# A change to a kernel

A Trainium2 kernel in raw Bass for eight cores. Each change is traced through the code before it is run; then its result is given, and at the end why.

## The inputs

From the reference program:

~~~python
D_MODEL = 1024
BATCH = 8
SEQ = 8192
DEPTH = 1
HEAD_DIM = 64
N_Q_HEADS = 8
N_KV_HEADS = 2
GQA_GROUP = N_Q_HEADS // N_KV_HEADS
D_ATTN = N_Q_HEADS * HEAD_DIM
D_KV = N_KV_HEADS * HEAD_DIM
D_CONV = D_MODEL - D_ATTN
D_MIX = D_ATTN + D_CONV
D_IN = D_ATTN + 2 * D_KV + 3 * D_CONV
WINDOW = 128
BLOCK = 128
CONV_WIDTH = 3
D_FF = 2816
ROPE_THETA = 10000.0
EPS = 1e-6
N_MOD = 6
def setup_inputs(seed: int = 0) -> dict:
    key = jax.random.key(seed)
    ks = jax.random.split(key, 20)
    f32 = jnp.float32
    nrm = lambda k, shape, scale: (jax.random.normal(k, shape, f32) * scale)
    gain = lambda k, shape: 1.0 + 0.05 * jax.random.normal(k, shape, f32)
    L = DEPTH
    return {
        "x": jax.random.normal(ks[0], (BATCH, SEQ, D_MODEL), f32),
        "c": jax.random.normal(ks[1], (BATCH, D_MODEL), f32),
        "positions": jnp.arange(SEQ, dtype=jnp.int32)[None, :]
                     + jax.random.randint(ks[2], (BATCH, 1), 0, 4096, dtype=jnp.int32),
        "ada_w": nrm(ks[3], (L, D_MODEL, N_MOD * D_MODEL), 0.5 * D_MODEL ** -0.5),
        "ada_b": nrm(ks[4], (L, N_MOD * D_MODEL), 0.02),
        "norm1_g": gain(ks[5], (L, D_MODEL)),
        "w_in": nrm(ks[6], (L, D_MODEL, D_IN), D_MODEL ** -0.5),
        "b_in": nrm(ks[7], (L, D_IN), 0.02),
        "conv_w": nrm(ks[8], (L, CONV_WIDTH, D_CONV), CONV_WIDTH ** -0.5),
        "attn_sinks": nrm(ks[9], (L, N_Q_HEADS), 0.5),
        "out_norm_attn_g": gain(ks[10], (L, D_ATTN)),
        "out_norm_conv_g": gain(ks[11], (L, D_CONV)),
        "w_o": nrm(ks[12], (L, D_MIX, D_MODEL), D_MIX ** -0.5),
        "norm2_g": gain(ks[13], (L, D_MODEL)),
        "w_up": nrm(ks[14], (L, D_MODEL, 2 * D_FF), D_MODEL ** -0.5),
        "ffn_conv_w": nrm(ks[15], (L, CONV_WIDTH, D_FF), CONV_WIDTH ** -0.5),
        "ffn_conv_b": nrm(ks[16], (L, D_FF), 0.02),
        "w_down": nrm(ks[17], (L, D_FF, D_MODEL), D_FF ** -0.5),
        "final_norm_g": gain(ks[18], (D_MODEL,)),
    }
~~~

## The kernel

This version passes the check below. Parts that the changes do not touch are left out, as marked.

~~~python
import math
from contextlib import ExitStack
import numpy as np
import concourse.bass as bass
import concourse.mybir as mybir
from concourse.bass_utils import run_bass_kernel_spmd
F32 = mybir.dt.float32
BF16 = mybir.dt.bfloat16
I32 = mybir.dt.int32
AF = mybir.ActivationFunctionType
ALU = mybir.AluOpType
D = 1024
DFF = 2816
NJ = DFF // 128
T = 512
EPS = 1e-6
C1 = 6.28125
C2 = 2 * math.pi - 6.28125
NWI = 2
NWU = 3
NWD = 8
A_KIND = ["q", "q", "q", "q", "k"] + ["xs", "gb", "gc"] * 4
DELTA = 0.10
MSPAN = 0.84
def staged(n, names, cost):
    for t in range(n + len(names) - 1):
        for s in range(len(names) - 1, -1, -1):
            if 0 <= t - s < n:
                yield names[s], t - s
        yield None, cost
def mixer_order(c):
# ... lines 32 to 38 left out
    yield None, 2.0
    yield "rstd1", 0
    yield None, 2.0
    yield from staged(4, ["xn1", "tr1", "ev1"], 2.5)
    yield from staged(21, ["win", "win_ev"], 2.2)
    yield from staged(5, ["rope_mm", "rope_ev"], 1.8)
    yield "css", 0
# ... lines 46 to 51 left out
    yield None, 2.0
    yield "rstd2", 0
    yield None, 2.0
    yield from staged(4, ["xn2", "tr2", "ev2"], 2.5)
def ffn_order(c):
    yield from staged(NJ, ["up", "conv", "gate"], 4.3)
    for ph in range(2):
        for j in range(NJ):
            yield "dn", ph * NJ + j
            yield None, 1.1
        for tt in range(4):
            yield "dn_ev", ph * 4 + tt
            if tt % 2 == 1:
                yield None, 1.0
    yield "sq3", 0
    yield None, 1.0
    yield "rstd3", 0
    yield None, 1.0
    for hf in range(2):
        yield "fin", hf
        yield None, 1.0
def schedule(NCH):
# ... lines 74 to 76 left out
    TF = sum(i for n, i in ffn_order(0) if n is None)
    TM = sum(i for n, i in mixer_order(0) if n is None)
# ... lines 79 to 101 left out
def score_tiles(c, qb):
    kbs = (["prev"] if c * 4 + qb > 0 else []) + ["cur"]
    return [(g, kb) for g in range(2) for kb in kbs]
def psum_uses(order):
    count = [0] * 8
    uses = {}
    def use(key, bank):
        uses[key] = (bank, count[bank])
        count[bank] += 1
# ... lines 111 to 115 left out
    for n, c, i in order:
# ... lines 117 to 130 left out
        elif n in ("atr", "wo"):
            use((n, c, i), 5 + i % 2)
        elif n == "tr2":
            use((n, c, i), [4, 7, 5, 6][i])
        elif n == "up":
            use(("gate", c, i), 2 * (i % 2))
            use(("val", c, i), 2 * (i % 2) + 1)
        elif n == "dn" and i % NJ == 0:
            for tt in range(4):
                use(("dn", c, (i // NJ) * 4 + tt), tt)
    return uses
def build_nc(S):
    NCH = S // T
    nc = bass.Bass("TRN2", target_bir_lowering=False)
    order = schedule(NCH)
    uses = psum_uses(order)
    def din(name, shape, dt=F32):
        return nc.dram_tensor(name, shape, dt, kind="ExternalInput").ap()
    x_d = din("x", [S, D])
# ... lines 150 to 172 left out
    out_d = nc.dram_tensor("out", [S, D], F32, kind="ExternalOutput").ap()
    ws_bf = nc.dram_tensor("ws_bf", [9 + NJ, 128, 8 * 256], BF16, kind="Internal").ap()
    wdn_bf = nc.dram_tensor("wdn_bf", [DFF, D], BF16, kind="Internal").ap()
    with ExitStack() as stack:
        def sb(name, shape, dt=F32):
            return stack.enter_context(nc.sbuf_tensor("sb_" + name, shape, dt))
        def sem(name):
            return stack.enter_context(nc.semaphore(name))
        ps = [stack.enter_context(nc.psum_tensor(f"ps{i}", [128, 512], F32)) for i in range(8)]
        psb = [p[:].bitcast(BF16) for p in ps]
        xin = [sb(f"xin{i}", [128, 4, D]) for i in range(2)]
        xn = [sb(f"xn{i}", [128, D], BF16) for i in range(2)]
        hTm = sb("hTm", [128, 8, T], BF16)
        hTf = sb("hTf", [128, 8, T], BF16)
        wsi = [sb(f"wsi{i}", [128, 8, 256], BF16) for i in range(NWI)]
        wsu = [sb(f"wsu{i}", [128, 8, 256], BF16) for i in range(NWU)]
        wdn = [sb(f"wdn{i}", [128, 512], BF16) for i in range(NWD)]
# ... lines 190 to 196 left out
        t1 = sb("t1", [128, T])
        t2 = sb("t2", [128, T])
        Vaug = [sb(f"Vaug{s}", [128, 4, 2, 65], BF16) for s in range(2)]
        maskb = [sb(f"maskb{i}", [128, T], BF16) for i in range(2)]
        pT = [sb(f"pT{i}", [128, T], BF16) for i in range(8)]
        yat = sb("yat", [128, 512])
        ynb = [sb(f"ynb{i}", [128, 512], BF16) for i in range(2)]
        xs_sb = [sb(f"xs_sb{i}", [128, T]) for i in range(2)]
        ub = [sb(f"ub{i}", [128, T + 2]) for i in range(2)]
        ucar = sb("ucar", [128, 4, 2])
        cbuf = [sb(f"cbuf{i}", [128, T]) for i in range(2)]
        ysq = [sb(f"ysq{i}", [128, T], BF16) for i in range(4)]
        ang, kf, rr, absr = xs_sb[0], xs_sb[1], cbuf[0], cbuf[1]
        yT = sb("yT", [128, 8, T], BF16)
        a1b = [sb(f"a1b{i}", [128, T]) for i in range(2)]
        fT = sb("fT", [128, NJ, T], BF16)
        gcar = sb("gcar", [128, NJ, 2])
        stt_ = sb("stt_", [128, 24])
        rs_v = sb("rs_v", [128, 24])
        rs_y = sb("rs_y", [128, 24])
        expo = sb("expo", [128, 8])
# ... lines 218 to 244 left out
        gcat = sb("gcat", [128, 8])
        fcw = sb("fcw", [128, NJ * 3])
        fcb = sb("fcb", [128, NJ])
        gfin_b = sb("gfin_b", [128, D])
        cst_f = a1b[0]
        ident_b = sb("ident_b", [128, 128], BF16)
        rperm_b = sb("rperm_b", [128, 128], BF16)
# ... lines 252 to 256 left out
        ps_full = [sem(f"ps{b}_full") for b in range(8)]
        ps_free = [sem(f"ps{b}_free") for b in range(8)]
# ... lines 259 to 263 left out
        d_wds = [sem(f"d_wdown_in{i}") for i in range(2)]
        d_wdo = [sem(f"d_wdown_out{i}") for i in range(2)]
        d_x = [[sem(f"d_x{i}{h}") for h in range(2)] for i in range(2)]
        d_out = [[sem(f"d_out{i}{h}") for h in range(2)] for i in range(2)]
        d_pos = sem("d_pos")
        d_wi = [sem(f"d_wsi{i}") for i in range(NWI)]
        d_wu = [sem(f"d_wsu{i}") for i in range(NWU)]
        d_wd = [sem(f"d_wdn{i}") for i in range(NWD)]
# ... lines 272 to 282 left out
        s_xn = sem("dve_xn")
        s_c0 = sem("act_conv0")
        s_ysq = sem("act_ysq")
        s_qk = sem("dve_qk")
        s_ynb = sem("dve_ynb")
        s_a1 = sem("act_a1")
        s_silu = sem("act_silu")
        s_wd = sem("pe_wdn")
        s_fin = sem("dve_fin")
        s_rstd = [sem(f"pool_rstd{w}") for w in range(3)]
        s_rsa = sem("pool_rstd_attn")
        v_seq = sem("dve_seq")
# ... lines 295 to 297 left out
        def freed(key):
            b, n = uses[key]
            return ps_free[b], n + 1
        def filled(key):
            b, n = uses[key]
            return ps_full[b], n + 1
        block = stack.enter_context(nc.Block())
        @block.tensor
        def _(e):
            def start_use(key):
                b, n = uses[key]
                if n > 0:
                    e.wait_ge(ps_free[b], n)
                return ps[b], psb[b], ps_full[b]
            e.wait_ge(s_const, 2)
            colv = {0: 0, 1: 1, 3: 2, 4: 3}
            for v in range(6):
                s = v % 2
                e.wait_ge(d_ada[s], 16 * (v // 2 + 1))
                if v in colv:
                    for oc in range(8):
                        col = colv[v] * 8 + oc
                        for kc in range(8):
                            ins = e.matmul(ps[0][:, col:col + 1], lhsT=adasb[s][:, kc, oc * 128:(oc + 1) * 128],
                                           rhs=ca_bf[:, kc:kc + 1], start=kc == 0, stop=kc == 7)
                    ins.then_inc(s_adaread if v < 4 else ps_full[0], 1)
                else:
                    for h in range(2):
                        p, _, full = start_use(("g", 0 if v == 2 else 1, h))
                        for kc in range(8):
                            ins = e.matmul(p[:, :], lhsT=ca_rep[:, kc, :], rhs=adasb[s][:, kc, h * 512:(h + 1) * 512],
                                           start=kc == 0, stop=kc == 7)
                        ins.then_inc(full, 1)
            for n, c, i in order:
                sK = c % 2
                if n in ("tr1", "tr2"):
                    m = (2 * c + (n == "tr2")) * 4 + i
                    e.wait_ge(s_xn, m + 1)
                    _, pb, full = start_use((n, c, i))
                    for kc in range(8):
                        ins = e.transpose(pb[:, kc * 128:(kc + 1) * 128], xn[i % 2][:, kc * 128:(kc + 1) * 128], ident_b[:])
                    ins.then_inc(full, 1)
                elif n == "win":
                    k = c * 9 + min(i // 2, 8)
# ... lines 342 to 344 left out
                    if i == 0:
                        e.wait_ge(*freed(("tr1", c, 3)))
                    p, _, full = start_use((n, c, i))
                    for kc in range(8):
# ... lines 349 to 405 left out
                elif n == "wo":
# ... lines 407 to 413 left out
                    for kc in range(8):
                        ins = e.matmul(p[:, :], lhsT=yT[:, kc, tt * 128:(tt + 1) * 128], rhs=Wo_sb[:, kc, h * 512:(h + 1) * 512],
                                       start=kc == 0, stop=kc == 7)
                    ins.then_inc(full, 1)
                elif n == "up":
                    k = c * NJ + i
                    e.wait_ge(d_wu[k % NWU], 16 * (k // NWU + 1))
                    if i == 0:
                        for tt in range(4):
                            e.wait_ge(*freed(("tr2", c, tt)))
                    for what, off in (("gate", 0), ("val", 128)):
                        p, _, full = start_use((what, c, i))
                        for kc in range(8):
                            ins = e.matmul(p[:, :], lhsT=wsu[k % NWU][:, kc, off:off + 128], rhs=hTf[:, kc, :],
                                           start=kc == 0, stop=kc == 7)
                        ins.then_inc(full, 1)
                elif n == "dn":
                    ph, j = divmod(i, NJ)
                    k = (c * 2 + ph) * NJ + j
                    e.wait_ge(d_wd[k % NWD], 16 * (k // NWD + 1))
                    if ph == 0:
                        e.wait_ge(*freed(("val", c, j)))
                    for tt in range(4):
                        if j == 0:
                            start_use(("dn", c, ph * 4 + tt))
                        ins = e.matmul(ps[tt][:, :], lhsT=fT[:, j, tt * 128:(tt + 1) * 128], rhs=wdn[k % NWD][:, :],
                                       start=j == 0, stop=j == NJ - 1)
                        if j == NJ - 1:
                            ins.then_inc(ps_full[tt], 1)
                    if j < NJ - 1:
                        ins.then_inc(s_wd, 1)
        @block.scalar
        def _(e):
            na = 0
            e.wait_ge(d_small, 18 * 16)
            e.activation(out=ca[:], in_=ccol[:], func=AF.Silu).then_inc(s_ca, 1)
            e.activation(out=esink[:], in_=sinks_b[:], func=AF.Exp).then_inc(s_ca, 1)
            for n, c, i in order:
                slot = c % 2
                if n == "trig":
# ... lines 454 to 457 left out
                    na += 1
                    e.activation(out=absr[:], in_=rr[:], func=AF.Abs).then_inc(a_seq, 1)
                    e.wait_ge(a_seq, na)
                    e.activation(out=cosT[:], in_=absr[:], func=AF.Sin, bias=halfpi[:, 0:1], scale=-1.0).then_inc(s_trig, 1)
                elif n == "sq1":
                    e.wait_ge(s_trig, c + 1)
                    for tt in range(4):
                        if tt % 2 == 0:
                            e.wait_ge(d_x[slot][tt // 2], 16 * (c // 2 + 1))
                        if 8 * c + tt > 0:
                            e.wait_ge(s_sq, 8 * c + tt)
                        e.activation(out=junk_m, in_=xin[slot][:, tt, :], func=AF.Square, scale=1.0 / 32,
# ... lines 470 to 480 left out
                elif n == "sq3":
                    for tt in range(4):
                        e.wait_ge(*freed(("dn", c, tt)))
                        e.wait_ge(*freed(("dn", c, 4 + tt)))
                        if tt == 0:
                            e.wait_ge(*freed(("val", c, NJ - 1)))
                        else:
                            e.wait_ge(s_sq3, 4 * c + tt)
                        e.activation(out=junk_f, in_=xin[slot][:, tt, :], func=AF.Square, scale=1.0 / 32,
                                     accum_out=stt_[:, 8 + tt:9 + tt]).then_inc(s_sq3, 1)
                elif n in ("ev1", "ev2"):
# ... lines 492 to 494 left out
                    key = ("tr1" if n == "ev1" else "tr2", c, i)
                    b, _ = uses[key]
                    e.wait_ge(*filled(key))
                    for kc in range(8):
                        ins = e.activation(out=hT[:, kc, i * 128:(i + 1) * 128], in_=psb[b][:, kc * 128:(kc + 1) * 128],
                                           func=AF.Identity, bias=sh[:, kc:kc + 1], scale=ac[:, kc:kc + 1])
                    ins.then_inc(ps_free[b], 1)
                elif n == "win_ev" and i < 17:
                    key = ("win", c, i)
# ... lines 504 to 506 left out
                    if kind in ("q", "k"):
                        e.wait_ge(*filled(key))
                        e.activation(out=qkraw[:, i, :], in_=ps[b][:, :], func=AF.Identity,
                                     bias=bcol[:, i:i + 1]).then_inc(ps_free[b], 1)
                    elif kind == "xs":
                        e.wait_ge(*filled(key))
# ... lines 513 to 520 left out
                    else:
                        e.wait_ge(*freed(key))
                        e.activation(out=ysq[cc][:], in_=yT[:, 4 + cc, :], func=AF.Square).then_inc(s_ysq, 1)
                elif n == "sc":
                    for k in range(len(score_tiles(c, i))):
                        key = ("sc", c, i * 4 + k)
                        b, _ = uses[key]
                        e.wait_ge(*filled(key))
                        e.activation(out=pT[(i * 4 + k) % 8][:], in_=ps[b][:, :], func=AF.Exp,
                                     scale=0.125).then_inc(ps_free[b], 1)
                elif n == "anorm":
                    e.wait_ge(*freed(("pv", c, 2 * i + 1)))
# ... lines 533 to 537 left out
                elif n == "aev":
                    key = ("atr", c, i)
                    b, _ = uses[key]
                    e.wait_ge(*filled(key))
                    e.activation(out=yT[:, 0:4, i * 128:(i + 1) * 128],
                                 in_=psb[b][:, 0:512].rearrange("p (k t) -> p k t", k=4),
                                 func=AF.Copy).then_inc(ps_free[b], 1)
                elif n == "conv":
                    k = c * NJ + i
                    key = ("gate", c, i)
                    b, _ = uses[key]
                    e.wait_ge(*filled(key))
                    if i >= 2:
                        e.wait_ge(*freed(("val", c, i - 2)))
                    elif c > 0 and i == 1:
                        e.wait_ge(s_sq3, 4 * c)
                    e.activation(out=a1b[i % 2][:], in_=ps[b][:, :], func=AF.Identity, bias=fcb[:, i:i + 1],
                                 scale=fcw[:, i * 3 + 2:i * 3 + 3]).then_inc(s_a1, 1)
                elif n == "gate":
                    e.wait_ge(*freed(("gate", c, i)))
                    e.activation(out=a1b[i % 2][:], in_=a1b[i % 2][:], func=AF.Silu).then_inc(s_silu, 1)
        @block.vector
        def _(e):
            nv = 0
# ... lines 562 to 570 left out
            e.memset(expo[:, 0:4], -0.5)
            e.memset(expo[:, 4:8], 0.5)
            e.memset(ucar[:].rearrange("p a b -> p (a b)"), 0.0)
            e.memset(gcar[:].rearrange("p a b -> p (a b)"), 0.0)
            for s in range(2):
                e.memset(Vaug[s][:].rearrange("p a b c -> p (a b c)"), 1.0)
                for g in range(2):
# ... lines 578 to 581 left out
            for gi in range(2):
                for h in range(2):
                    b, _ = uses[("g", gi, h)]
                    e.wait_ge(*filled(("g", gi, h)))
                    e.tensor_tensor(out=g_b[gi][:, h * 512:(h + 1) * 512], in0=ps[b][:, :],
                                    in1=g_b[gi][:, h * 512:(h + 1) * 512], op=ALU.add).then_inc(ps_free[b], 1)
# ... lines 588 to 613 left out
            for n, c, i in order:
# ... lines 615 to 630 left out
                elif n == "rope_b":
                    e.wait_ge(v_seq, nv)
                    e.scalar_tensor_tensor(out=rr[:], in0=kf[:], scalar=-C1, in1=ang[:], op0=ALU.mult, op1=ALU.add).then_inc(v_seq, 1)
                    e.wait_ge(v_seq, nv + 1)
                    e.scalar_tensor_tensor(out=rr[:], in0=kf[:], scalar=-C2, in1=rr[:], op0=ALU.mult, op1=ALU.add).then_inc(v_seq, 1)
                    e.wait_ge(v_seq, nv + 2)
                    nv += 2
                    e.tensor_scalar(out=rr[:], in0=rr[:], scalar1=3.1415925, scalar2=-3.1415925, op0=ALU.min,
                                    op1=ALU.max).then_inc(s_rr, 1)
                elif n in ("xn1", "xn2"):
                    w = int(n == "xn2")
                    m = (2 * c + w) * 4 + i
                    if i == 0:
                        e.wait_ge(s_rstd[w], c + 1)
                    if m >= 2:
                        cm, wm, tm = (m - 2) // 8, (m - 2) // 4 % 2, (m - 2) % 4
                        e.wait_ge(*filled(("tr2" if wm else "tr1", cm, tm)))
                    e.tensor_scalar(out=xn[i % 2][:], in0=xin[slot][:, i, :], scalar1=rs_y[:, 4 * w + i:4 * w + i + 1],
                                    scalar2=None, op0=ALU.mult).then_inc(s_xn, 1)
                elif n == "win_ev" and i >= 17:
                    key = ("win", c, i)
                    b, _ = uses[key]
                    e.wait_ge(*filled(key))
                    e.tensor_tensor(out=Vaug[sK][:, i - 17, :, 0:64], in0=ps[b][:, 0:128].rearrange("p (g d) -> p g d", g=2),
                                    in1=bv_b[:].rearrange("p (g d) -> p g d", g=2), op=ALU.add).then_inc(ps_free[b], 1)
                elif n == "win_ev" and A_KIND[i] == "gb":
                    key = ("win", c, i)
# ... lines 658 to 732 left out
                elif n == "ayn":
# ... lines 734 to 738 left out
                    e.tensor_scalar(out=ynb[i % 2][:], in0=yat[:], scalar1=rs_y[:, 12 + i:13 + i],
                                    scalar2=rc_i[:, i:i + 1], op0=ALU.mult, op1=ALU.mult).then_inc(s_ynb, 1)
                elif n == "wo_ev":
                    tt, h = divmod(i, 2)
                    key = ("wo", c, i)
                    b, _ = uses[key]
                    e.wait_ge(*filled(key))
                    xc = xin[slot][:, tt, h * 512:(h + 1) * 512]
                    e.scalar_tensor_tensor(out=xc, in0=ps[b][:, :], scalar=rs_y[:, 16 + tt:17 + tt], in1=xc,
                                           op0=ALU.mult, op1=ALU.add).then_inc(ps_free[b], 1)
                elif n == "conv":
                    b, _ = uses[("gate", c, i)]
                    a1 = a1b[i % 2]
                    w0 = fcw[:, i * 3:i * 3 + 1]
                    w1 = fcw[:, i * 3 + 1:i * 3 + 2]
                    e.wait_ge(s_a1, c * NJ + i + 1)
                    e.scalar_tensor_tensor(out=a1[:, 1:T], in0=ps[b][:, 0:T - 1], scalar=w1, in1=a1[:, 1:T],
                                           op0=ALU.mult, op1=ALU.add).then_inc(v_seq, 1)
                    e.wait_ge(v_seq, nv + 1)
                    e.scalar_tensor_tensor(out=a1[:, 2:T], in0=ps[b][:, 0:T - 2], scalar=w0, in1=a1[:, 2:T],
                                           op0=ALU.mult, op1=ALU.add).then_inc(v_seq, 1)
                    e.wait_ge(v_seq, nv + 2)
                    e.scalar_tensor_tensor(out=a1[:, 0:2], in0=gcar[:, i, 0:2], scalar=w0, in1=a1[:, 0:2],
                                           op0=ALU.mult, op1=ALU.add).then_inc(v_seq, 1)
                    e.wait_ge(v_seq, nv + 3)
                    e.scalar_tensor_tensor(out=a1[:, 0:1], in0=gcar[:, i, 1:2], scalar=w1, in1=a1[:, 0:1],
                                           op0=ALU.mult, op1=ALU.add).then_inc(v_seq, 1)
                    nv += 4
                    e.wait_ge(v_seq, nv)
                    e.tensor_copy(out=gcar[:, i, :], in_=ps[b][:, T - 2:T]).then_inc(ps_free[b], 1)
                elif n == "gate":
                    b, _ = uses[("val", c, i)]
                    e.wait_ge(s_silu, c * NJ + i + 1)
                    e.wait_ge(*filled(("val", c, i)))
                    if c == 0 and i == 0:
                        for s in range(2):
                            e.wait_ge(d_wdo[s], 16 * (NJ // 2))
                    e.tensor_tensor(out=fT[:, i, :], in0=a1b[i % 2][:], in1=ps[b][:, :], op=ALU.mult).then_inc(ps_free[b], 1)
                elif n == "dn_ev":
                    ph, tt = divmod(i, 4)
                    e.wait_ge(*filled(("dn", c, i)))
                    xc = xin[slot][:, tt, ph * 512:(ph + 1) * 512]
                    e.tensor_tensor(out=xc, in0=xc, in1=ps[tt][:, :], op=ALU.add).then_inc(ps_free[tt], 1)
                elif n == "fin":
                    e.wait_ge(s_rstd[2], c + 1)
                    for tt in (i * 2, i * 2 + 1):
                        e.scalar_tensor_tensor(out=xin[slot][:, tt, :], in0=xin[slot][:, tt, :], scalar=rs_y[:, 8 + tt:9 + tt],
                                               in1=gfin_b[:], op0=ALU.mult, op1=ALU.mult).then_inc(s_fin, 1)
        @block.gpsimd
        def _(e):
            np_ = 0
            def add_eps(cols, src, np_):
                e.tensor_scalar(out=rs_v[:, cols], in0=src, scalar1=EPS, scalar2=None, op0=ALU.add).then_inc(p_seq, 1)
                e.wait_ge(p_seq, np_ + 1)
                return np_ + 1
            def load_x(c, half):
                t0 = c * T + half * 256
                e.dma_start(out=xin[c % 2][:, half * 2:half * 2 + 2, :],
                            in_=x_d[t0:t0 + 256, :].rearrange("(t p) d -> p t d", p=128)).then_inc(d_x[c % 2][half], 16)
            def load_pos(c):
                e.dma_start(out=posi[:], in_=pos_d[0:1, c * T:(c + 1) * T].partition_broadcast(128)).then_inc(d_pos, 16)
            def ada_piece(v):
                e.dma_start(out=adasb[v % 2], in_=adaw_d[:, v * D:(v + 1) * D].rearrange("(k p) n -> p k n", p=128)
                            ).then_inc(d_ada[v % 2], 16)
# ... lines 803 to 821 left out
            if NCH > 1:
                e.wait_ge(*filled(("g", 1, 1)))
                for half in range(2):
                    load_x(1, half)
            e.wait_ge(s_const, 2)
            for n, c, i in order:
                if n == "trig" and c + 1 < NCH:
                    e.wait_ge(s_rr, c + 1)
                    load_pos(c + 1)
                elif n in ("rstd1", "rstd2", "rstd3"):
                    w = int(n[-1]) - 1
                    if w < 2:
                        e.wait_ge(s_sq, 8 * c + 4 * w + 4)
                        if c > 0:
                            e.wait_ge(s_xn, 8 * (c - 1) + 4 * w + 4)
                    else:
                        e.wait_ge(s_sq3, 4 * (c + 1))
# ... lines 839 to 854 left out
                elif n == "fin":
                    t0 = c * T + i * 256
                    e.wait_ge(s_fin, 4 * c + 2 * (i + 1))
                    e.dma_start(out=out_d[t0:t0 + 256, :].rearrange("(t p) d -> p t d", p=128),
                                in_=xin[c % 2][:, i * 2:(i + 1) * 2, :]).then_inc(d_out[c % 2][i], 16)
                    if c + 2 < NCH:
                        e.wait_ge(d_out[c % 2][i], 16 * (c // 2 + 1))
                        load_x(c + 2, i)
            for s in range(2):
                for h in range(2):
                    if NCH > s:
                        e.wait_ge(d_out[s][h], 16 * ((NCH - s + 1) // 2))
        @block.sync
        def _(e):
            def small(dst, src):
                e.dma_start(out=dst, in_=src).then_inc(d_small, 16)
# ... lines 871 to 903 left out
            def load_wi(k):
                c, p = divmod(k, 9)
                if c == 0:
                    e.wait_ge(d_cwi[p // 3], 16)
                if k >= NWI:
                    c0, p0 = divmod(k - NWI, 9)
                    e.wait_ge(*filled(("win", c0, 20 if p0 == 8 else 2 * p0 + 1)))
                e.dma_start(out=wsi[k % NWI][:], in_=ws_bf[p].rearrange("p (k n) -> p k n", k=8)).then_inc(d_wi[k % NWI], 16)
            def load_wu(k):
                c, j = divmod(k, NJ)
                if c == 0:
                    e.wait_ge(d_cwu[j // 4], 16)
                if k >= NWU:
                    e.wait_ge(*filled(("val", *divmod(k - NWU, NJ))))
                e.dma_start(out=wsu[k % NWU][:], in_=ws_bf[9 + j].rearrange("p (k n) -> p k n", k=8)).then_inc(d_wu[k % NWU], 16)
            def load_wd(k):
                cp, j = divmod(k, NJ)
                c, ph = divmod(cp, 2)
                if k >= NWD:
                    cp0, j0 = divmod(k - NWD, NJ)
                    if j0 < NJ - 1:
                        e.wait_ge(s_wd, cp0 * (NJ - 1) + j0 + 1)
                    else:
                        e.wait_ge(*filled(("dn", cp0 // 2, cp0 % 2 * 4 + 3)))
                e.dma_start(out=wdn[k % NWD][:], in_=wdn_bf[j * 128:(j + 1) * 128, ph * 512:(ph + 1) * 512]
                            ).then_inc(d_wd[k % NWD], 16)
            for s in range(2):
                e.wait_ge(d_wdo[s], 16 * (NJ // 2))
            issued = {"wi": 0, "wu": 0, "wd": 0}
            for n, c, i in order:
                if n == "win" and i % 2 == 0 and i < 17:
                    upto = min(c * 9 + i // 2 + NWI, 9 * NCH)
                    for k in range(issued["wi"], upto):
                        load_wi(k)
                    issued["wi"] = max(issued["wi"], upto)
                elif n == "up":
                    upto = min(c * NJ + i + NWU, NJ * NCH)
                    for k in range(issued["wu"], upto):
                        load_wu(k)
                    issued["wu"] = max(issued["wu"], upto)
# ... lines 944 to 949 left out
def _host_consts():
# ... lines 951 to 963 left out
    invf = np.tile(inv, 4)[:, None].astype(np.float32)
    return ident, rperm, masks, invf
def _col(v):
    v = np.asarray(v, dtype=np.float32)
    return np.ascontiguousarray(v.reshape(-1, 128).T)
# ... lines 969 to 992 left out
    gate = w_up[:, :DFF].reshape(8, 128, NJ, 128)
    val = w_up[:, DFF:].reshape(8, 128, NJ, 128)
# ... lines 995 to 1001 left out
    fcw = np.ascontiguousarray(fw.reshape(3, NJ, 128).transpose(2, 1, 0)).reshape(128, NJ * 3)
    fcb = _col(np.asarray(ffn_conv_b[0], f))
# ... lines 1004 to 1027 left out
def run(x, c, positions, shared, n_cores, S):
    nc = build_nc(S)
    in_maps = []
    for b in range(n_cores):
        m = dict(shared)
        m["x"] = np.ascontiguousarray(np.asarray(x[b], np.float32))
        m["pos"] = np.ascontiguousarray(np.asarray(positions[b], np.int32)[None, :])
        m["ccol"] = _col(np.asarray(c[b], np.float32))
        in_maps.append(m)
    res = run_bass_kernel_spmd(nc, in_maps, core_ids=list(range(n_cores)))
    return np.stack([np.asarray(r["out"], np.float32) for r in res.results], axis=0), res
def kernel(x, c, positions, ada_w, ada_b, norm1_g, w_in, b_in, conv_w, attn_sinks, out_norm_attn_g, out_norm_conv_g,
           w_o, norm2_g, w_up, ffn_conv_w, ffn_conv_b, w_down, final_norm_g):
    x = np.asarray(x)
    B, S, _ = x.shape
    shared = _prep_shared(ada_w, ada_b, norm1_g, w_in, b_in, conv_w, attn_sinks, out_norm_attn_g, out_norm_conv_g, w_o,
                          norm2_g, w_up, ffn_conv_w, ffn_conv_b, w_down, final_norm_g)
    out, _ = run(x, np.asarray(c), np.asarray(positions), shared, B, S)
    return out.astype(np.float32)
~~~

## The check

Each version is built for the chip and then run in the instruction-level simulator with its race detector on. The run must end, and the outputs must be finite and agree with the reference within bounds. A version can fail by a data race, a semaphore race, a deadlock, NaN or inf, wrong values, a read of memory that it has not written, or a refusal by the build. The simulator fills memory that was never written with NaN and refuses most reads of bytes that still belong to an earlier tile.

## Change 1, to the kernel above

~~~diff
--- before.py
+++ after.py
@@ -17,8 +17,10 @@
 C1 = 6.28125
 C2 = 2 * math.pi - 6.28125
 NWI = 2
-NWU = 3
+NWU = 4
+NA1 = 3
 NWD = 8
+DNB = 4
 A_KIND = ["q", "q", "q", "q", "k"] + ["xs", "gb", "gc"] * 4
 DELTA = 0.10
 MSPAN = 0.84
@@ -39,7 +41,10 @@
     yield None, 2.0
     yield "rstd1", 0
     yield None, 2.0
-    yield from staged(4, ["xn1", "tr1", "ev1"], 2.5)
+    for i in range(4):
+        yield "xn1", i
+        yield None, 1.2
+    yield from staged(4, ["tr1", "ev1"], 2.2)
     yield from staged(21, ["win", "win_ev"], 2.2)
     yield from staged(5, ["rope_mm", "rope_ev"], 1.8)
     yield "css", 0
@@ -52,13 +57,28 @@
     yield None, 2.0
     yield "rstd2", 0
     yield None, 2.0
-    yield from staged(4, ["xn2", "tr2", "ev2"], 2.5)
+    for i in range(4):
+        yield "xn2", i
+        yield None, 1.2
+    yield from staged(4, ["tr2", "ev2"], 2.2)
 def ffn_order(c):
-    yield from staged(NJ, ["up", "conv", "gate"], 4.3)
+    for t in range(NJ + 3):
+        if t >= 3:
+            yield "mul", t - 3
+        if t < NJ:
+            yield "gate", t
+        if t in (1, 2):
+            yield "ldx", t - 1
+        if 1 <= t < NJ + 1:
+            yield "val", t - 1
+            yield "conv", t - 1
+        if 2 <= t < NJ + 2:
+            yield "silu", t - 2
+        yield None, 3.6 if 0 < t < NJ else 1.8 if t <= NJ else 0.5
     for ph in range(2):
-        for j in range(NJ):
+        for j in range(0, NJ, DNB):
             yield "dn", ph * NJ + j
-            yield None, 1.1
+            yield None, 1.1 * min(DNB, NJ - j)
         for tt in range(4):
             yield "dn_ev", ph * 4 + tt
             if tt % 2 == 1:
@@ -132,9 +152,10 @@
             use((n, c, i), 5 + i % 2)
         elif n == "tr2":
             use((n, c, i), [4, 7, 5, 6][i])
-        elif n == "up":
-            use(("gate", c, i), 2 * (i % 2))
-            use(("val", c, i), 2 * (i % 2) + 1)
+        elif n == "gate":
+            use((n, c, i), i % 2)
+        elif n == "val":
+            use((n, c, i), 2 + i % 2)
         elif n == "dn" and i % NJ == 0:
             for tt in range(4):
                 use(("dn", c, (i // NJ) * 4 + tt), tt)
@@ -181,7 +202,6 @@
         ps = [stack.enter_context(nc.psum_tensor(f"ps{i}", [128, 512], F32)) for i in range(8)]
         psb = [p[:].bitcast(BF16) for p in ps]
         xin = [sb(f"xin{i}", [128, 4, D]) for i in range(2)]
-        xn = [sb(f"xn{i}", [128, D], BF16) for i in range(2)]
         hTm = sb("hTm", [128, 8, T], BF16)
         hTf = sb("hTf", [128, 8, T], BF16)
         wsi = [sb(f"wsi{i}", [128, 8, 256], BF16) for i in range(NWI)]
@@ -198,8 +218,10 @@
         t2 = sb("t2", [128, T])
         Vaug = [sb(f"Vaug{s}", [128, 4, 2, 65], BF16) for s in range(2)]
         maskb = [sb(f"maskb{i}", [128, T], BF16) for i in range(2)]
-        pT = [sb(f"pT{i}", [128, T], BF16) for i in range(8)]
-        yat = sb("yat", [128, 512])
+        pT_all = sb("pT", [128, 8, T], BF16)
+        pT = [pT_all[:, i, :] for i in range(8)]
+        xn = [pT_all[:, 2 * i:2 * i + 2, :].rearrange("p a t -> p (a t)") for i in range(4)]
+        yat = t1
         ynb = [sb(f"ynb{i}", [128, 512], BF16) for i in range(2)]
         xs_sb = [sb(f"xs_sb{i}", [128, T]) for i in range(2)]
         ub = [sb(f"ub{i}", [128, T + 2]) for i in range(2)]
@@ -208,9 +230,11 @@
         ysq = [sb(f"ysq{i}", [128, T], BF16) for i in range(4)]
         ang, kf, rr, absr = xs_sb[0], xs_sb[1], cbuf[0], cbuf[1]
         yT = sb("yT", [128, 8, T], BF16)
-        a1b = [sb(f"a1b{i}", [128, T]) for i in range(2)]
+        a1b = [sb(f"a1b{i}", [128, T]) for i in range(NA1)]
         fT = sb("fT", [128, NJ, T], BF16)
         gcar = sb("gcar", [128, NJ, 2])
+        gfix = sb("gfix", [128, NJ, 2])
+        gtmp = sb("gtmp", [128, NJ, 1])
         stt_ = sb("stt_", [128, 24])
         rs_v = sb("rs_v", [128, 24])
         rs_y = sb("rs_y", [128, 24])
@@ -245,6 +269,7 @@
         gcat = sb("gcat", [128, 8])
         fcw = sb("fcw", [128, NJ * 3])
         fcb = sb("fcb", [128, NJ])
+        fcw3 = fcw[:].rearrange("p (j w) -> p j w", w=3)
         gfin_b = sb("gfin_b", [128, D])
         cst_f = a1b[0]
         ident_b = sb("ident_b", [128, 128], BF16)
@@ -264,6 +289,7 @@
         d_wds = [sem(f"d_wdown_in{i}") for i in range(2)]
         d_wdo = [sem(f"d_wdown_out{i}") for i in range(2)]
         d_x = [[sem(f"d_x{i}{h}") for h in range(2)] for i in range(2)]
+        d_xf = [[sem(f"d_xfirst{i}{h}") for h in range(2)] for i in range(2)]
         d_out = [[sem(f"d_out{i}{h}") for h in range(2)] for i in range(2)]
         d_pos = sem("d_pos")
         d_wi = [sem(f"d_wsi{i}") for i in range(NWI)]
@@ -286,6 +312,9 @@
         s_qk = sem("dve_qk")
         s_ynb = sem("dve_ynb")
         s_a1 = sem("act_a1")
+        s_car = sem("act_carry")
+        s_fix = sem("pool_carry")
+        s_fixc = sem("pool_fix")
         s_silu = sem("act_silu")
         s_wd = sem("pe_wdn")
         s_fin = sem("dve_fin")
@@ -331,11 +360,13 @@
             for n, c, i in order:
                 sK = c % 2
                 if n in ("tr1", "tr2"):
-                    m = (2 * c + (n == "tr2")) * 4 + i
-                    e.wait_ge(s_xn, m + 1)
+                    if i == 0:
+                        e.wait_ge(s_xn, 8 * c + (8 if n == "tr2" else 4))
                     _, pb, full = start_use((n, c, i))
-                    for kc in range(8):
-                        ins = e.transpose(pb[:, kc * 128:(kc + 1) * 128], xn[i % 2][:, kc * 128:(kc + 1) * 128], ident_b[:])
+                    for kc in (2 * i, 2 * i + 1):
+                        for tt in range(4):
+                            col = (kc % 2) * T + tt * 128
+                            ins = e.transpose(pb[:, col:col + 128], xn[tt][:, kc * 128:(kc + 1) * 128], ident_b[:])
                     ins.then_inc(full, 1)
                 elif n == "win":
                     k = c * 9 + min(i // 2, 8)
@@ -415,33 +446,37 @@
                         ins = e.matmul(p[:, :], lhsT=yT[:, kc, tt * 128:(tt + 1) * 128], rhs=Wo_sb[:, kc, h * 512:(h + 1) * 512],
                                        start=kc == 0, stop=kc == 7)
                     ins.then_inc(full, 1)
-                elif n == "up":
+                elif n in ("gate", "val"):
                     k = c * NJ + i
-                    e.wait_ge(d_wu[k % NWU], 16 * (k // NWU + 1))
-                    if i == 0:
+                    if n == "gate":
+                        e.wait_ge(d_wu[k % NWU], 16 * (k // NWU + 1))
+                    if n == "gate" and i == 0:
                         for tt in range(4):
                             e.wait_ge(*freed(("tr2", c, tt)))
-                    for what, off in (("gate", 0), ("val", 128)):
-                        p, _, full = start_use((what, c, i))
-                        for kc in range(8):
-                            ins = e.matmul(p[:, :], lhsT=wsu[k % NWU][:, kc, off:off + 128], rhs=hTf[:, kc, :],
-                                           start=kc == 0, stop=kc == 7)
-                        ins.then_inc(full, 1)
+                    off = 0 if n == "gate" else 128
+                    p, _, full = start_use((n, c, i))
+                    for kc in range(8):
+                        ins = e.matmul(p[:, :], lhsT=wsu[k % NWU][:, kc, off:off + 128], rhs=hTf[:, kc, :],
+                                       start=kc == 0, stop=kc == 7)
+                    ins.then_inc(full, 1)
                 elif n == "dn":
-                    ph, j = divmod(i, NJ)
-                    k = (c * 2 + ph) * NJ + j
-                    e.wait_ge(d_wd[k % NWD], 16 * (k // NWD + 1))
-                    if ph == 0:
-                        e.wait_ge(*freed(("val", c, j)))
+                    ph, j0 = divmod(i, NJ)
+                    j1 = min(j0 + DNB, NJ)
                     for tt in range(4):
-                        if j == 0:
+                        if j0 == 0:
                             start_use(("dn", c, ph * 4 + tt))
-                        ins = e.matmul(ps[tt][:, :], lhsT=fT[:, j, tt * 128:(tt + 1) * 128], rhs=wdn[k % NWD][:, :],
-                                       start=j == 0, stop=j == NJ - 1)
-                        if j == NJ - 1:
-                            ins.then_inc(ps_full[tt], 1)
-                    if j < NJ - 1:
-                        ins.then_inc(s_wd, 1)
+                        for j in range(j0, j1):
+                            k = (c * 2 + ph) * NJ + j
+                            if tt == 0:
+                                e.wait_ge(d_wd[k % NWD], 16 * (k // NWD + 1))
+                                if ph == 0:
+                                    e.wait_ge(*freed(("val", c, j)))
+                            ins = e.matmul(ps[tt][:, :], lhsT=fT[:, j, tt * 128:(tt + 1) * 128], rhs=wdn[k % NWD][:, :],
+                                           start=j == 0, stop=j == NJ - 1)
+                            if j == NJ - 1:
+                                ins.then_inc(ps_full[tt], 1)
+                            elif tt == 3:
+                                ins.then_inc(s_wd, 1)
         @block.scalar
         def _(e):
             na = 0
@@ -463,7 +498,10 @@
                     e.wait_ge(s_trig, c + 1)
                     for tt in range(4):
                         if tt % 2 == 0:
-                            e.wait_ge(d_x[slot][tt // 2], 16 * (c // 2 + 1))
+                            if c < 2:
+                                e.wait_ge(d_xf[c][tt // 2], 16)
+                            else:
+                                e.wait_ge(d_x[slot][tt // 2], 16 * (c // 2))
                         if 8 * c + tt > 0:
                             e.wait_ge(s_sq, 8 * c + tt)
                         e.activation(out=junk_m, in_=xin[slot][:, tt, :], func=AF.Square, scale=1.0 / 32,
@@ -495,8 +533,8 @@
                     key = ("tr1" if n == "ev1" else "tr2", c, i)
                     b, _ = uses[key]
                     e.wait_ge(*filled(key))
-                    for kc in range(8):
-                        ins = e.activation(out=hT[:, kc, i * 128:(i + 1) * 128], in_=psb[b][:, kc * 128:(kc + 1) * 128],
+                    for kc in (2 * i, 2 * i + 1):
+                        ins = e.activation(out=hT[:, kc, :], in_=psb[b][:, (kc % 2) * T:(kc % 2 + 1) * T],
                                            func=AF.Identity, bias=sh[:, kc:kc + 1], scale=ac[:, kc:kc + 1])
                     ins.then_inc(ps_free[b], 1)
                 elif n == "win_ev" and i < 17:
@@ -526,7 +564,7 @@
                         key = ("sc", c, i * 4 + k)
                         b, _ = uses[key]
                         e.wait_ge(*filled(key))
-                        e.activation(out=pT[(i * 4 + k) % 8][:], in_=ps[b][:, :], func=AF.Exp,
+                        e.activation(out=pT[(i * 4 + k) % 8], in_=ps[b][:, :], func=AF.Exp,
                                      scale=0.125).then_inc(ps_free[b], 1)
                 elif n == "anorm":
                     e.wait_ge(*freed(("pv", c, 2 * i + 1)))
@@ -544,18 +582,23 @@
                                  func=AF.Copy).then_inc(ps_free[b], 1)
                 elif n == "conv":
                     k = c * NJ + i
-                    key = ("gate", c, i)
-                    b, _ = uses[key]
-                    e.wait_ge(*filled(key))
-                    if i >= 2:
-                        e.wait_ge(*freed(("val", c, i - 2)))
-                    elif c > 0 and i == 1:
+                    b, _ = uses[("gate", c, i)]
+                    e.wait_ge(*filled(("gate", c, i)))
+                    if k >= NA1:
+                        e.wait_ge(*freed(("val", *divmod(k - NA1, NJ))))
+                    if c > 0 and i < NA1 and k % NA1 == 1:
                         e.wait_ge(s_sq3, 4 * c)
-                    e.activation(out=a1b[i % 2][:], in_=ps[b][:, :], func=AF.Identity, bias=fcb[:, i:i + 1],
+                    e.activation(out=a1b[k % NA1][:], in_=ps[b][:, :], func=AF.Identity, bias=fcb[:, i:i + 1],
                                  scale=fcw[:, i * 3 + 2:i * 3 + 3]).then_inc(s_a1, 1)
-                elif n == "gate":
+                    if c > 0 and i == 0:
+                        e.wait_ge(s_fixc, 2 * c)
+                    e.activation(out=gcar[:, i, :], in_=ps[b][:, T - 2:T], func=AF.Copy).then_inc(s_car, 1)
+                elif n == "silu":
+                    k = c * NJ + i
                     e.wait_ge(*freed(("gate", c, i)))
-                    e.activation(out=a1b[i % 2][:], in_=a1b[i % 2][:], func=AF.Silu).then_inc(s_silu, 1)
+                    if c > 0:
+                        e.wait_ge(s_fix, k - NJ + 1)
+                    e.activation(out=a1b[k % NA1][:], in_=a1b[k % NA1][:], func=AF.Silu).then_inc(s_silu, 1)
         @block.vector
         def _(e):
             nv = 0
@@ -571,7 +614,6 @@
             e.memset(expo[:, 0:4], -0.5)
             e.memset(expo[:, 4:8], 0.5)
             e.memset(ucar[:].rearrange("p a b -> p (a b)"), 0.0)
-            e.memset(gcar[:].rearrange("p a b -> p (a b)"), 0.0)
             for s in range(2):
                 e.memset(Vaug[s][:].rearrange("p a b c -> p (a b c)"), 1.0)
                 for g in range(2):
@@ -639,13 +681,11 @@
                                     op1=ALU.max).then_inc(s_rr, 1)
                 elif n in ("xn1", "xn2"):
                     w = int(n == "xn2")
-                    m = (2 * c + w) * 4 + i
                     if i == 0:
                         e.wait_ge(s_rstd[w], c + 1)
-                    if m >= 2:
-                        cm, wm, tm = (m - 2) // 8, (m - 2) // 4 % 2, (m - 2) % 4
-                        e.wait_ge(*filled(("tr2" if wm else "tr1", cm, tm)))
-                    e.tensor_scalar(out=xn[i % 2][:], in0=xin[slot][:, i, :], scalar1=rs_y[:, 4 * w + i:4 * w + i + 1],
+                    if i == 0 and n == "xn1" and c > 0:
+                        e.wait_ge(*filled(("tr2", c - 1, 3)))
+                    e.tensor_scalar(out=xn[i], in0=xin[slot][:, i, :], scalar1=rs_y[:, 4 * w + i:4 * w + i + 1],
                                     scalar2=None, op0=ALU.mult).then_inc(s_xn, 1)
                 elif n == "win_ev" and i >= 17:
                     key = ("win", c, i)
@@ -747,33 +787,25 @@
                     e.scalar_tensor_tensor(out=xc, in0=ps[b][:, :], scalar=rs_y[:, 16 + tt:17 + tt], in1=xc,
                                            op0=ALU.mult, op1=ALU.add).then_inc(ps_free[b], 1)
                 elif n == "conv":
+                    k = c * NJ + i
+                    a1 = a1b[k % NA1]
                     b, _ = uses[("gate", c, i)]
-                    a1 = a1b[i % 2]
-                    w0 = fcw[:, i * 3:i * 3 + 1]
-                    w1 = fcw[:, i * 3 + 1:i * 3 + 2]
-                    e.wait_ge(s_a1, c * NJ + i + 1)
-                    e.scalar_tensor_tensor(out=a1[:, 1:T], in0=ps[b][:, 0:T - 1], scalar=w1, in1=a1[:, 1:T],
-                                           op0=ALU.mult, op1=ALU.add).then_inc(v_seq, 1)
-                    e.wait_ge(v_seq, nv + 1)
-                    e.scalar_tensor_tensor(out=a1[:, 2:T], in0=ps[b][:, 0:T - 2], scalar=w0, in1=a1[:, 2:T],
-                                           op0=ALU.mult, op1=ALU.add).then_inc(v_seq, 1)
-                    e.wait_ge(v_seq, nv + 2)
-                    e.scalar_tensor_tensor(out=a1[:, 0:2], in0=gcar[:, i, 0:2], scalar=w0, in1=a1[:, 0:2],
-                                           op0=ALU.mult, op1=ALU.add).then_inc(v_seq, 1)
-                    e.wait_ge(v_seq, nv + 3)
-                    e.scalar_tensor_tensor(out=a1[:, 0:1], in0=gcar[:, i, 1:2], scalar=w1, in1=a1[:, 0:1],
-                                           op0=ALU.mult, op1=ALU.add).then_inc(v_seq, 1)
-                    nv += 4
+                    e.wait_ge(s_car, k + 1)
+                    e.scalar_tensor_tensor(out=a1[:, 1:T], in0=ps[b][:, 0:T - 1], scalar=fcw[:, i * 3 + 1:i * 3 + 2],
+                                           in1=a1[:, 1:T], op0=ALU.mult, op1=ALU.add).then_inc(v_seq, 1)
+                    nv += 1
                     e.wait_ge(v_seq, nv)
-                    e.tensor_copy(out=gcar[:, i, :], in_=ps[b][:, T - 2:T]).then_inc(ps_free[b], 1)
-                elif n == "gate":
+                    e.scalar_tensor_tensor(out=a1[:, 2:T], in0=ps[b][:, 0:T - 2], scalar=fcw[:, i * 3:i * 3 + 1],
+                                           in1=a1[:, 2:T], op0=ALU.mult, op1=ALU.add).then_inc(ps_free[b], 1)
+                elif n == "mul":
+                    k = c * NJ + i
                     b, _ = uses[("val", c, i)]
-                    e.wait_ge(s_silu, c * NJ + i + 1)
+                    e.wait_ge(s_silu, k + 1)
                     e.wait_ge(*filled(("val", c, i)))
                     if c == 0 and i == 0:
                         for s in range(2):
                             e.wait_ge(d_wdo[s], 16 * (NJ // 2))
-                    e.tensor_tensor(out=fT[:, i, :], in0=a1b[i % 2][:], in1=ps[b][:, :], op=ALU.mult).then_inc(ps_free[b], 1)
+                    e.tensor_tensor(out=fT[:, i, :], in0=a1b[k % NA1][:], in1=ps[b][:, :], op=ALU.mult).then_inc(ps_free[b], 1)
                 elif n == "dn_ev":
                     ph, tt = divmod(i, 4)
                     e.wait_ge(*filled(("dn", c, i)))
@@ -794,7 +826,7 @@
             def load_x(c, half):
                 t0 = c * T + half * 256
                 e.dma_start(out=xin[c % 2][:, half * 2:half * 2 + 2, :],
-                            in_=x_d[t0:t0 + 256, :].rearrange("(t p) d -> p t d", p=128)).then_inc(d_x[c % 2][half], 16)
+                            in_=x_d[t0:t0 + 256, :].rearrange("(t p) d -> p t d", p=128)).then_inc(d_xf[c % 2][half], 16)
             def load_pos(c):
                 e.dma_start(out=posi[:], in_=pos_d[0:1, c * T:(c + 1) * T].partition_broadcast(128)).then_inc(d_pos, 16)
             def ada_piece(v):
@@ -828,6 +860,23 @@
                 if n == "trig" and c + 1 < NCH:
                     e.wait_ge(s_rr, c + 1)
                     load_pos(c + 1)
+                elif n == "conv":
+                    k = c * NJ + i
+                    if c > 0:
+                        e.wait_ge(*freed(("gate", c, i)))
+                        e.tensor_tensor(out=a1b[k % NA1][:, 0:2], in0=a1b[k % NA1][:, 0:2], in1=gfix[:, i, :],
+                                        op=ALU.add).then_inc(s_fix, 1)
+                elif n == "silu" and i == NJ - 1 and c + 1 < NCH:
+                    w0, w1 = fcw3[:, :, 0:1], fcw3[:, :, 1:2]
+                    e.wait_ge(s_car, (c + 1) * NJ)
+                    if c > 0:
+                        e.wait_ge(s_fix, c * NJ)
+                    e.tensor_tensor(out=gfix[:, :, 1:2], in0=gcar[:, :, 1:2], in1=w0, op=ALU.mult)
+                    e.tensor_tensor(out=gfix[:, :, 0:1], in0=gcar[:, :, 0:1], in1=w0, op=ALU.mult)
+                    e.tensor_tensor(out=gtmp[:], in0=gcar[:, :, 1:2], in1=w1, op=ALU.mult).then_inc(s_fixc, 1)
+                    e.wait_ge(s_fixc, 2 * c + 1)
+                    e.tensor_tensor(out=gfix[:, :, 0:1], in0=gfix[:, :, 0:1], in1=gtmp[:], op=ALU.add).then_inc(s_fixc, 1)
+                    e.wait_ge(s_fixc, 2 * c + 2)
                 elif n in ("rstd1", "rstd2", "rstd3"):
                     w = int(n[-1]) - 1
                     if w < 2:
@@ -857,9 +906,6 @@
                     e.wait_ge(s_fin, 4 * c + 2 * (i + 1))
                     e.dma_start(out=out_d[t0:t0 + 256, :].rearrange("(t p) d -> p t d", p=128),
                                 in_=xin[c % 2][:, i * 2:(i + 1) * 2, :]).then_inc(d_out[c % 2][i], 16)
-                    if c + 2 < NCH:
-                        e.wait_ge(d_out[c % 2][i], 16 * (c // 2 + 1))
-                        load_x(c + 2, i)
             for s in range(2):
                 for h in range(2):
                     if NCH > s:
@@ -936,8 +982,13 @@
                     for k in range(issued["wi"], upto):
                         load_wi(k)
                     issued["wi"] = max(issued["wi"], upto)
-                elif n == "up":
-                    upto = min(c * NJ + i + NWU, NJ * NCH)
+                elif n == "ldx" and 0 < c < NCH - 1:
+                    e.wait_ge(d_out[(c + 1) % 2][i], 16 * ((c + 1) // 2))
+                    t0 = (c + 1) * T + i * 256
+                    e.dma_start(out=xin[(c + 1) % 2][:, i * 2:i * 2 + 2, :],
+                                in_=x_d[t0:t0 + 256, :].rearrange("(t p) d -> p t d", p=128)).then_inc(d_x[(c + 1) % 2][i], 16)
+                elif n == "val":
+                    upto = min(c * NJ + i + NWU + 1, NJ * NCH)
                     for k in range(issued["wu"], upto):
                         load_wu(k)
                     issued["wu"] = max(issued["wu"], upto)
~~~

### Trace

1. The hunks, in order.
   - Constants: NWU 4, NA1 3, DNB 4.
   - `mixer_order`: four `xn` steps, then staged `tr`/`ev`.
   - `ffn_order`: mul, gate, ldx, val, conv, silu; `dn` every fourth j.
   - `psum_uses`: gate on banks 0/1, val on 2/3.
   - Buffers: `xn` is a view of `pT_all`, `yat = t1`, a third `a1b`; new `gfix`, `gtmp`, `fcw3`.
   - Semaphores: `d_xf` (4), `s_car`, `s_fix`, `s_fixc`.
   - PE: transposes by kc pair, split gate/val, grouped `dn`.
   - ACT: sq1 waits, ev by kc pair, conv plus `gcar` copy, silu.
   - DVE: `gcar` memset dropped, `xn` waits, two-step conv, mul.
   - Pool: carry fix, `load_x` signals `d_xf`, reload removed.
   - SP: `ldx` and the `val`-driven weight loads.

2. Space. `xn` gives back 4096 bytes per partition and `yat` 2048. `wsu` adds 4096, `a1b` 2048, `gfix` 176 and `gtmp` 88. The net is +264 bytes before any padding. The full total cannot be formed because allocations are left out. Seven semaphores are added.

3. FFN order against banks. At t the list is mul t-3, gate t, val t-1, conv t-1, silu t-2. Gate 2 needs bank 0 freed by conv 0 on DVE, issued at t=1, before t=2. Val 2 (t=3) needs bank 2 freed by mul 0, the first entry of t=3, which needs silu 0 from t=2. Last: mul 21 comes at t=24, before `dn`. Every producer stands earlier, so no cycle forms here.

4. Does DVE touch `a1` too early, since `s_a1` is no longer waited for? DVE waits `s_car >= k+1`, carried by the ACT copy after the conv activation. The Trainium skill's PSUM page gives ScalarE a strict FIFO queue and ties an attached increment to completion of its instruction; the `ev1` loop likewise signals only on its last activation. That increment also keeps ACT's read of the gate bank ahead of DVE's read, so those two do not collide.

5. `a1b` rotation. Conv k uses slot k%3 and waits for val k-3 freed, meaning mul k-3 has read the slot. For c=1, i=0, k=22 is slot 1 and waits for val 19; `k % NA1 == 1` adds `s_sq3 >= 4`. The definition of `junk_f` is left out; the old condition placed it on `a1b[1]`, and the new one selects that same buffer. `sq3` itself first waits for val 21 freed, behind every mul.

6. Carry arithmetic. Output 0 needs w1·x[-1] + w0·x[-2]; `gfix[0]` is `gcar[0]*w0 + gcar[1]*w1`. Output 1 needs w0·x[-1] and `gfix[1] = gcar[1]*w0`; the x[0] term comes from DVE's `a1[:, 1:T]` step. The values agree. Chunk 0 adds nothing, equal to the old zero carry, and `gcar` is fully written by 22 copies before Pool first reads it, so the removed memset leaves no unwritten read.

7. Carry ordering.
   - Pool at silu 21 of chunk c waits `s_car >= (c+1)*22`, and for c>0 `s_fix >= c*22`, so earlier `gfix` readers are done.
   - Can the fourth `tensor_tensor` read stale data from the unsignalled second one? It waits for the third to complete. Each core works through its instructions in its own order, so the third's completion covers the second too.
   - ACT's first overwrite of `gcar` in chunk c waits `s_fixc >= 2*c`: 2 for c=1, and exactly two increments come per chunk.
   - The add waits for the gate free, signalled by DVE's second step, itself behind the first. Silu waits `s_fix >= k-22+1`: k=22 needs 1, k=43 needs 22. These match Pool's count.

8. `xn` over `pT`. Chunk c writes `xn1` after `filled(tr2, c-1, 3)`; PE completes matmuls in order, so the previous chunk's pv reads are past. `tr1` waits `s_xn >= 8c+4`, all four tiles. The exps write `pT` after a score matmul that follows `tr1` on PE. For `xn2`, DVE has already passed `wo_ev`, which waits for a PE `wo` matmul issued after pv and `tr1`. A view `p a t -> p (a t)` over two adjacent rows is 1024 bf16, as before.

9. `yat = t1`. Both are [128,512] fp32. ACT's read in `anorm` feeds the Pool statistic before `ayn` on DVE; rope lies in another part of the mixer. Lines naming `t1` between 658 and 738 are left out, so their waits cannot be read here.

10. Transposes. kc 2i and 2i+1 fill columns 0..511 and 512..1023 of one 2 KiB bf16 bank; `ev` copies each half to `hT[:, kc, :]`, with bias and scale per kc as needed. The four steps cover kc 0..7. `win` 0 waits for the last `tr1` free, after the others on ACT.

11. Weight loads. At val 0, `upto` is 5: loads 0..3 go without a slot wait, load 4 waits for val 0. Gates 0 and 1 need only loads 0 and 1. At val i, load i+4 waits for that same val, which PE reaches without it, and gate i+4 stands later. The fill of val also covers the gate half of the slot.

12. `dn` groups are 0..3, ..., 20..21. `s_wd` is raised at tt=3 in j order, 21 per phase, matching `cp0 * (NJ - 1) + j0 + 1`. A group needs up to k+3 while NWD is 8. The SP branch, lines 944 to 949, is left out, so how far it runs ahead is unseen. The four accumulators sit in four banks with one start each.

13. x loads. Chunks 0 and 1 wait `d_xf >= 16`. Chunk 2 is loaded at c=1, after `d_out[0][i] >= 16`, and is awaited as `d_x[0] >= 16`. Chunk 3 waits `d_out[1] >= 16`. With 16 chunks the last load is chunk 15 at c=14, with `d_out[1] >= 112` for seven stores. Could sq1 precede `ldx` in the merged order? `ldx` 1 falls at cost 5.4 of about 136.6; if `DELTA` is the mixer's start fraction it starts near 13.7. `schedule` is partly left out. The end waits for `d_out` stay.

14. Weighing. The riskiest new access is `xn` in `pT`'s bytes, closed by `e.wait_ge(*filled(("tr2", c - 1, 3)))` and the `wo` path for `xn2`. The carry across Pool, ACT and DVE is closed by `s_fixc`, `s_fix` and the gate free. Doubt remains over the left-out users of `t1`, the `dn` loads and the merge. The forecast is a pass.

Verdict before the run: it passes the check (chance of passing: 84 in 100).

### Result

The version passed the check.

## Why change 1 passed

A near version failed with a data race:

~~~text
PsumBankConflict: PSUM bank conflict (core 0): DVE READ(ps0) and the earlier Activation READ(ps0) both use PSUM bank 0, partitions 0-31, and nothing orders them: the earlier instruction is Activation instruction #70 and engine DVE is only synchronized with Activation instructions through #69.
Prior Instruction I-20043 : ACT Activation out=[dt.float32@sb_gcar_set:[[44, 128], [1, 2]]] in=[dt.float32@ps0_set+510:[[512, 128], [1, 2]], 0, 1, 0] func=ActivationFunctionType.Copy  update:S[act_carry]++1
[cut]
~~~

From that version to this one:

~~~diff
--- before.py
+++ after.py
@@ -791,10 +791,9 @@
                     a1 = a1b[k % NA1]
                     b, _ = uses[("gate", c, i)]
-                    e.wait_ge(s_a1, k + 1)
+                    e.wait_ge(s_car, k + 1)
                     e.scalar_tensor_tensor(out=a1[:, 1:T], in0=ps[b][:, 0:T - 1], scalar=fcw[:, i * 3 + 1:i * 3 + 2],
                                            in1=a1[:, 1:T], op0=ALU.mult, op1=ALU.add).then_inc(v_seq, 1)
                     nv += 1
                     e.wait_ge(v_seq, nv)
-                    e.wait_ge(s_car, k + 1)
                     e.scalar_tensor_tensor(out=a1[:, 2:T], in0=ps[b][:, 0:T - 2], scalar=fcw[:, i * 3:i * 3 + 1],
                                            in1=a1[:, 2:T], op0=ALU.mult, op1=ALU.add).then_inc(ps_free[b], 1)
~~~

The place where the near version broke is the gate bank. In the kernel before the change, Activation read that bank once per `conv`, under `s_a1`, and DVE itself saved the carry with `tensor_copy` after its other reads; one engine's order and `s_a1` protected it. The change moves the carry copy to Activation, so Activation now reads the bank twice: the `conv` activation (`s_a1`), then `gcar[:, i, :]` from `ps[b][:, T - 2:T]` (`s_car`).

The near version let DVE's first `scalar_tensor_tensor` start on `s_a1`, and waited for `s_car` only before the second. Its message names this pair: DVE READ(ps0) against the Activation Copy into `gcar`, reading `ps0_set+510`, which updates `act_carry`. DVE was synchronized through Activation #69 (likely the `s_a1` activation) and the copy is #70. The passing version puts `e.wait_ge(s_car, k + 1)` before the first DVE read. Activation's queue is strict FIFO, so this covers the earlier activation too.

The deciding rule is on the Trainium skill's PSUM page, and the message agrees: two engines may not use one bank and quadrant at once, reads against reads included, even at different columns. The page measures wrong data and status 1004 on trn2; the near version on a chip is not run.

The trace in hindsight. The forecast was right. Step 4 decided it: it asks about the dropped `s_a1` wait and closes on `s_car >= k+1`, saying the increment "keeps ACT's read of the gate bank ahead of DVE's read". The near version's message is that same collision. Step 14 ranked `xn` in `pT`'s bytes as riskier, yet the bank was closed earlier.

Recounted: +264 bytes, `s_fixc` at 2 per chunk, `s_fix` 1 and 22, `d_out[1]` 112, cost 5.4 of 136.6.

Steps 5 (`junk_f`), 8 (mixer order), 9 (users of `t1`), 12 (the `dn` branch on SP) and 13 (`schedule`, `DELTA` a guess) rested on left-out lines. The pass settles those doubts for the checker only.

To carry over. When an evacuation or carry read of a PSUM bank moves to another engine and is to come before the other engine's accesses to the same bank and quadrant, check that the first of those accesses waits on a signal that covers the last read, not on one that covers only an earlier instruction, even if both only read.
